# A change to a kernel

A Trainium2 kernel in raw Bass. Each change is traced through the code before it is run; then its result is given, and at the end why.

## The inputs

From the reference program:

~~~python
D_MODEL = 1024
BATCH = 1
SEQ = 256
DEPTH = 2
HEAD_DIM = 64
MIX_HALF = D_MODEL // 2
SGU_GROUPS = 4
SGU_WIDTH = MIX_HALF
SGU_GROUP_DIM = SGU_WIDTH // SGU_GROUPS
CHUNK = 128
DIFF_HEADS = MIX_HALF // (2 * HEAD_DIM)
DIFF_QK = DIFF_HEADS * 2 * HEAD_DIM
DIFF_V = DIFF_HEADS * 2 * HEAD_DIM
Q_BLOCK = 128
DIL_PAIRS = ((128, 1), (512, 4), (2048, 16))
DIL_GROUPS = len(DIL_PAIRS)
DIL_HEADS = MIX_HALF // HEAD_DIM
DIL_WIDTH = DIL_HEADS * HEAD_DIM
WIN_BLOCK = 128
CONV_WIDTH = MIX_HALF
CONV_K = 31
EVEN_IN = 2 * SGU_WIDTH + 2 * DIFF_QK + DIFF_V
ODD_IN = 2 * DIL_GROUPS * DIL_WIDTH + DIL_WIDTH + 2 * CONV_WIDTH
MIX_OUT = SGU_WIDTH + DIFF_V
N_EVEN = (DEPTH + 1) // 2
N_ODD = DEPTH // 2
N_EXPERTS = 16
N_EXPERT_GROUPS = 4
EXPERTS_PER_GROUP = N_EXPERTS // N_EXPERT_GROUPS
TOP_K = 2
EXPERT_FF = D_MODEL // 2
RMS_EPS = 1e-6
LN_EPS = 1e-5
kernel_name = 'hybrid_sgu_diffattn_dilated_conformer_moe'
~~~

The reference program's inputs, by name, type and shape:

~~~text
x: float32 [1, 256, 1024]
c: float32 [1, 1024]
norm1_g: float32 [2, 1024]
norm2_g: float32 [2, 1024]
ada_w: float32 [2, 1024, 6144]
ada_b: float32 [2, 6144]
ev_w_in: float32 [1, 1024, 2560]
ev_w_out: float32 [1, 1024, 1024]
sgu_ln_g: float32 [1, 512]
sgu_ln_b: float32 [1, 512]
sgu_w: float32 [1, 4, 128, 128]
sgu_b: float32 [1, 4, 128]
lam_q1: float32 [1, 64]
lam_k1: float32 [1, 64]
lam_q2: float32 [1, 64]
lam_k2: float32 [1, 64]
diff_subln_g: float32 [1, 128]
od_w_in: float32 [1, 1024, 4608]
od_w_out: float32 [1, 1024, 1024]
conv_w: float32 [1, 31, 512]
conv_b: float32 [1, 512]
conv_ln_g: float32 [1, 512]
conv_ln_b: float32 [1, 512]
router_w: float32 [1024, 16]
router_b: float32 [16]
moe_w_gu: float32 [2, 16, 1024, 1024]
moe_w_down: float32 [2, 16, 512, 1024]
final_g: float32 [1024]
~~~

## The kernel

This version passes the check below. Parts that the changes do not touch are left out, as marked.

~~~python
from contextlib import ExitStack
import concourse.bass as bass
from concourse import mybir
ALU = mybir.AluOpType
ACT = mybir.ActivationFunctionType
AX = mybir.AxisListType.X
F32 = mybir.dt.float32
F32R = mybir.dt.float32r
I32 = mybir.dt.int32
P = 128
D = 1024
KC = D // P
# ... lines 13 to 21 stand in the diff
LAM_INIT = 0.2
TAPS = 31
# ... lines 24 to 27 left out
C_ALL = C_RW + KC * 16
R_LNG, R_LNB, R_SUBG, R_LAM, R_RB = 0, 512, 1024, 1152, 1408
R_ALL = R_RB
# ... lines 31 to 59 stand in the diff
    return SLOTS * (GROUPS[g][1] - GROUPS[g][0])
def chunks(g, n):
# ... lines 62 to 70 left out
def t_uses(l):
    out = [("H", g, n) for g, n, k in FIRST_ROWS if k == 3]
    for b in range(BLOCKS):
        if b:
            out.append(("T", b - 1))
# ... lines 76 to 83 stand in the diff
    return l * len(Y_USES) + Y_USES.index(use) + 1
def h_at(l, *use):
# ... lines 86 to 96 left out
PRE_AT = [0, len(PRE[0]) + len(BODY[0])]
# ... lines 98 to 100 left out
        self.slot = at % PANELS
        self.before = at // PANELS
        self.landed = 16 * (self.before + 1)
        self.done = self.before + 1
def pre_place(l, item):
    return Place(PRE_AT[l] + PRE[l].index(item))
def body_place(l, item):
    return Place(BODY_AT[l] + BODY[l].index(item))
# ... lines 109 to 127 left out
def trunk(nc, x, cols, rows, router_b, ada_w, ev_w_in, ev_w_out, sgu_w, od_w_in, od_w_out, w_gu, w_down,
          final_g, out):
    ctx = ExitStack()
    with ctx:
# ... lines 132 to 145 left out
        slot_no = dist[:, 0, 0:P]
        small = sb("small", [P, 896])
        flag = sb("flag", [P, 2], I32)
        HEAD, TAIL = 7168, 5632
        scr = sb("scr", [P, HEAD])
        mod = sb("mod", [P, 2, 48])
        table = sb("table", [P, 344])
        order = sb("order", [P, 16], I32)
        rb_row = sb("rb_row", [P, 16])
        with nc.sbuf_tensor("tail", [P, TAIL], F32) as tail:
            pass
        bank = [ctx.enter_context(nc.psum_tensor(f"bank{b}", [P, 512], F32)) for b in range(8)]
# ... lines 158 to 160 left out
        def view(off, *dims, base=scr):
            n = 1
            for d in dims:
                n *= d
            if base is scr and off >= HEAD:
                base, off = tail, off - HEAD
            v = base[:, off:off + n]
            if len(dims) == 2:
# ... lines 169 to 174 stand in the diff
        ssq, rms_t, rstd = sm(8, 2), sm(10, 2), sm(12, 2)
        shift = lambda l, s, c: mod[:, l, 24 * s + c:24 * s + c + 1]
        scale = lambda l, s, c: mod[:, l, 24 * s + 8 + c:24 * s + 9 + c]
        nslope = sm(80, 2, 8)
        qscale = sm(96, 4)
# ... lines 180 to 198 left out
        oh1 = sm(552, 2, 16)
        oh2 = sm(584, 2, 16)
        gates = sm(616, 2, 16)
        no16 = sm(648, 16)
        g4 = [sm(664 + 8 * k, 2, 4) for k in range(6)]
# ... lines 204 to 210 stand in the diff
        qT = [view(0, 4, 256), view(1024, 4, 256)]
        kT = [view(2048, 4, 256), view(3072, 4, 256)]
        vv = view(4096, 2, 512)
        idx = view(7168, 256).bitcast(I32)
        uu, vg, vn = view(5120, 2, 512), view(6144, 2, 512), view(7168, 2, 512)
# ... lines 216 to 234 left out
        pg = [view(512 * k, 2, 2 * P) for k in range(2)]
        pt = [view(1024 + 512 * k, 2, 2 * P) for k in range(2)]
        hg = [view(2048 + 2048 * k, 8, 4 * SLOTS) for k in range(2)]
        actT = [view(6144 + 256 * k, 2, P) for k in range(2)]
        ysb = [hT_all[:, 512 * k:512 * k + 512] for k in range(2)]
# ... lines 240 to 249 stand in the diff
        x_in, cols_in, rows_in, rb_in, fg_in, sguw_in = (sem(n) for n in (
            "x_in", "cols_in", "rows_in", "rb_in", "fg_in", "sguw_in"))
# ... lines 252 to 261 left out
        misc_full, misc_free = sem("misc_full"), sem("misc_free")
# ... lines 263 to 276 left out
        ov_pe = [sem(f"over_pe{l}") for l in range(2)]
        ov_dve = [sem(f"over_dve{l}") for l in range(2)]
# ... lines 279 to 281 left out
        pg_built, order_ready, slots_ready, first_done = (sem(n) for n in (
# ... lines 283 to 292 left out
        gu_v = [w_gu[l].rearrange("e (h c p) m -> h e p c m", h=2, p=P) for l in range(2)]
        dn_v = [w_down[l].rearrange("e (c p) m -> e p c m", p=P) for l in range(2)]
# ... lines 295 to 301 stand in the diff
            return BLOCKS * l + b + 1
        FILLS = [[("in", n, h) for n, _ in EV_ORDER for h in range(2)] + [("out", j, t) for j in range(2) for t in range(2)],
# ... lines 304 to 309 left out
        def wait_fill(eng, l, f):
            pl = pre_place(l, FILLS[l][f][:2])
            eng.wait_ge(panel_done[pl.slot], pl.done)
# ... lines 313 to 316 left out
        def _(sp):
            def load(pl, dst, src, wait):
                if wait:
                    sp.wait_ge(panel_done[pl.slot], pl.before)
                sp.dma_start(dst, src).then_inc(panel_in[pl.slot], 16)
            def load_pre(l):
                offs = dict(EV_ORDER if l == 0 else OD_ORDER)
                for k, (kind, n) in enumerate(PRE[l]):
                    pl = Place(PRE_AT[l] + k)
                    if kind == "ada":
                        src = ada_v[l][n // 4, n % 4]
                    elif kind == "in":
                        src = (ev_v if l == 0 else od_v)[:, :, offs[n]:offs[n] + W]
                    else:
                        src = out_v[l][:, :, n * W:(n + 1) * W]
                    load(pl, panel(pl.slot), src, PRE_AT[l] + k >= PANELS)
                    if l == 0 and k == 3:
# ... lines 334 to 357 stand in the diff
                over = sp.value_load(flag[0:1, l:l + 1])
                with sp.If(over > 0):
                    end = BODY_AT[l] + len(BODY[l])
# ... lines 361 to 371 stand in the diff
                load_body(l)
                overflow(l)
        @block.gpsimd
        def _(pool):
# ... lines 376 to 378 left out
            pool.affine_select(out=ident[:, :], in_=ident[:, :], compare_op=ALU.not_equal, fill=1.0, base=0,
                               pattern=[[-1, P]], channel_multiplier=1).then_inc(consts, 1)
            pool.affine_select(out=tri[:, :], in_=ones[:, :], compare_op=ALU.is_gt, fill=0.0, base=0,
                               pattern=[[1, P]], channel_multiplier=-1).then_inc(consts, 1)
            pool.iota(no16, [[1, 16]], base=0, channel_multiplier=0,
                      allow_small_or_imprecise_dtypes=True).then_inc(consts, 1)
            for v in range(8):
                pool.memset(nslope[:, 0, v:v + 1], -(2.0 ** (-2 * (v // 2 + 1))))
                last = pool.memset(nslope[:, 1, v:v + 1], -(2.0 ** -(v + 1)))
            last.then_inc(half_step, 1)
# ... lines 389 to 395 left out
            pool.iota(idx, [[-1, 2 * P]], base=P + 256, channel_multiplier=1).then_inc(dist_i, 1)
            pool.iota(dist[:, 1, :], [[-1, 2 * P]], base=P, channel_multiplier=1,
                      allow_small_or_imprecise_dtypes=True).then_inc(const_step, 1)
            pool.wait_ge(const_step, 3)
            pool.affine_select(out=dist[:, 0, :], in_=dist[:, 1, :], compare_op=ALU.is_ge, fill=BIG, base=P,
                               pattern=[[-1, 2 * P]], channel_multiplier=1).then_inc(const_step, 1)
            pool.wait_ge(const_step, 4)
            pool.affine_select(out=dist[:, 1, :], in_=dist[:, 0, :], compare_op=ALU.is_ge, fill=BIG, base=0,
                               pattern=[[1, 2 * P]], channel_multiplier=-1).then_inc(dist_i, 1)
# ... lines 405 to 407 left out
            def root(n):
                to, of = roots[n]
                pool.wait_ge(pow_asked, n + 1)
                pool.tensor_tensor(to, of, minus_half.to_broadcast([P, of.shape[1]]), ALU.pow).then_inc(pow_done, 1)
            root(0)
            pool.wait_ge(sguw_in, 16)
            pool.affine_select(out=sgw, in_=sgw, compare_op=ALU.is_ge, fill=0.0, base=0,
                               pattern=[[0, 4], [-1, P]], channel_multiplier=1).then_inc(sguw_masked, 1)
            for n in range(1, 5):
# ... lines 417 to 422 stand in the diff
            pool.dma_start(fgrow, final_g.partition_broadcast(P)).then_inc(fg_in, 16)
            root(9)
        @block.tensor
        def _(pe):
            turn, misc = Turn(), Turn()
            def take(which):
                sems = turn_free if which is turn else misc_free
# ... lines 430 to 452 left out
            def ada_sum(acc, a, pl):
                take(misc)
                pe.wait_ge(panel_done[pl.slot], pl.done)
# ... lines 456 to 475 left out
            def fill(l, f):
                p = f // 2
                kind, name, _ = FILLS[l][f]
                pl = pre_place(l, (kind, name))
# ... lines 480 to 487 left out
                first, last = (4, 3) if conv_first else (0, KC - 1)
                half = 1 - f % 2 if conv_first else f % 2
                x_part, w = (mixT if kind == "out" else hT), panel(pl.slot)
                if f % 2 == 0:
                    pe.wait_ge(panel_in[pl.slot], pl.landed)
# ... lines 493 to 508 left out
            def attention(l, g, between):
                base = 6 * (g if l == 0 else g + 1)
# ... lines 511 to 561 left out
            def even():
                base = 0
                ada = lambda j: ada_sum(acc_even, j % 2, pre_place(0, ("ada", j)))
# ... lines 565 to 596 left out
            def odd():
# ... lines 598 to 623 left out
                ada = lambda j: (lambda: ada_sum(acc_odd, j % 2, pre_place(1, ("ada", j))))
# ... lines 625 to 656 left out
            def gather(b, ccs, slots, w):
                for c, cc in enumerate(ccs):
                    for t in range(T):
                        for x_part in (x_hi, x_lo):
                            ins = pe.matmul(b[:, c * w:(c + 1) * w], x_part[:, t, cc * P:(cc + 1) * P],
# ... lines 662 to 687 stand in the diff
                        o = (2 * k + t) * P
                        ins = pe.transpose(b[:, o:o + P], p[:, t, k * P:(k + 1) * P], ident[:, :])
                return ins
            def scatter_part(p, k, y, t, m, first, last):
                r = slice(64 * m, 64 * m + 64)
                return pe.matmul(bank[4 + 2 * t + m][:, :], p[r, k, t * P:(t + 1) * P], y[r, :], start=first, stop=last)
            def experts(l):
                def fill_y(*use):
                    if y_at(l, *use) > 1:
                        pe.wait_ge(y_free, y_at(l, *use) - 1)
                    return bank[2]
# ... lines 699 to 702 left out
                def rows(g, n, k):
                    if n == 0:
                        pe.wait_ge(p_built, mapped(l, g))
                    b = (fill_y if k == 2 else fill_t)("H", g, n)
                    gather(b, chunks(g, n), pcur[g % 2], width(g)).then_inc(h_full if k == 2 else t_full, 1)
                def rows_there(g, half):
                    for gg, n, k in sum(ROWS_AT.values(), FIRST_ROWS):
# ... lines 710 to 738 stand in the diff
                        pe.wait_ge(t_free, t_at(l, "PT", b // 2))
                    for t in range(T):
                        for m in range(2):
                            ins = scatter_part(pt[b // 2 % 2], b % 2, ysb[b % 2], t, m, b == 0, b == BLOCKS - 1)
                            if b == BLOCKS - 1:
# ... lines 744 to 747 left out
                for b in range(BLOCKS):
# ... lines 749 to 753 left out
                    for g, n, k in ROWS_AT.get(b, []):
                        rows(g, n, k)
                    if b % 2 == 1 or b == BLOCKS - 1:
                        pe.wait_ge(pg_built, built(l, b // 2))
                        slots_T(fill_t("PT", b // 2), pg[b // 2 % 2], range(2 if b % 2 else 1)).then_inc(t_full, 1)
# ... lines 759 to 766 stand in the diff
                        for m in range(4):
# ... lines 768 to 773 left out
                scatter(BLOCKS - 1)
            def overflow(l):
                pe.wait_ge(flag_ready, l + 1)
                over = pe.value_load(flag[0:1, l:l + 1])
# ... lines 778 to 802 stand in the diff
            transposes([sgw[:, g, :] for g in range(4)])
# ... lines 804 to 815 left out
        def _(act):
            turn = Turn()
            def turn_copy(dst, n):
                act.wait_ge(turn_full, turn.value(1))
                turn.tick()
                act.activation(dst, n, ACT.Copy).then_inc(turn_free, 1)
# ... lines 822 to 854 left out
            def attention(l, g, between):
                base = 6 * (g if l == 0 else g + 1)
# ... lines 857 to 935 left out
            def experts(l):
# ... lines 937 to 943 left out
                def turn_out(kind, n, dst, w):
                    act.wait_ge(t_full, t_at(l, kind, n))
                    act.activation(dst.rearrange("p a b -> p (a b)")[:, 0:w], bank[3][:, 0:w], ACT.Copy).then_inc(t_free, 1)
                rows_in_place(0, 0)
                for b in range(BLOCKS):
                    if b >= 1:
                        turn_out("T", b - 1, actT[(b - 1) % 2], 256)
                    for g, n, k in ROWS_AT.get(b, []):
                        if n % 2 == 0:
                            rows_in_place(g, n)
                    if b % 2 == 1 or b == BLOCKS - 1:
# ... lines 955 to 965 stand in the diff
                act.wait_ge(flag_ready, l + 1)
# ... lines 967 to 976 stand in the diff
            act.wait_ge(consts, 4)
# ... lines 978 to 992 left out
        def _(dve):
            misc = Turn()
            steps = [0]
            def step(ins):
                steps[0] += 1
                ins.then_inc(dve_step, 1)
                dve.wait_ge(dve_step, steps[0])
# ... lines 1000 to 1003 left out
            def ada_acc(acc, j, pl, blocks=range(KC)):
                a, w = acc[j % 2], panel(pl.slot)
                for c in blocks:
                    if c == 0:
                        dve.wait_ge(panel_in[pl.slot], pl.landed)
# ... lines 1009 to 1013 left out
                    ins.then_inc(*((ada_step, 1) if c < KC - 1 else (panel_done[pl.slot], 1)))
# ... lines 1015 to 1020 left out
            def ada_out(l, j):
                misc_in()
                ada_add(l, j, bank[7]).then_inc(misc_free, 1)
            def gate_row2_out():
                misc_in()
                dve.tensor_copy(gb[:, 1, 0:W], bank[7][:, :]).then_inc(misc_free, 1)
            def gates_out(s, halves=(0, 1)):
                for h in halves:
                    misc_in()
                    dve.tensor_copy(gb[:, s, h * W:(h + 1) * W], bank[7][:, :]).then_inc(misc_free, 1)
            ada = lambda j: ada_acc(acc_even, j, pre_place(0, ("ada", j)))
            def open_phase(ph):
                l, s = ph // 2, ph % 2
                o = C_NG + 8 * (2 * l + s)
                dve.wait_ge(misc_free, misc.n)
# ... lines 1036 to 1047 left out
            def rstd_of(ph):
                dve.wait_ge(ssq_ready, 2 * (ph + 1))
                dve.tensor_scalar(rms_t, ssq, 1.0 / D, RMS_EPS, ALU.mult, ALU.add).then_inc(pow_asked, 1)
# ... lines 1051 to 1192 left out
            def odd():
# ... lines 1194 to 1208 left out
                def taps(js):
                    for j in js:
                        for c in range(4):
                            src = glu[:, c, j:j + 256]
# ... lines 1213 to 1277 left out
                cc = qT[0].rearrange("p a b -> p (a b)").rearrange("p (h n) -> p h n", h=16)
                def weighted(g):
                    step(dve.tensor_tensor(og[:, g], og[:, g], w_od[:, g, :].unsqueeze(2).to_broadcast([P, 16, 64]), ALU.mult))
                def group_weights():
# ... lines 1282 to 1291 left out
                    dve.wait_ge(misc_free, misc.n)
# ... lines 1293 to 1296 left out
                dve.wait_ge(misc_free, misc.n)
                weighted(2)
                dve.tensor_tensor(cc, cc, og[:, 2], ALU.add).then_inc(cout_ready, 1)
# ... lines 1300 to 1310 left out
            def route(l):
# ... lines 1312 to 1314 left out
                dve.tensor_tensor(lg, logits, one2[0].unsqueeze(2).to_broadcast([P, 2, 16]), ALU.subtract)\
                   .then_inc(misc_free, 1)
                dve.wait_ge(misc_free, misc.n)
# ... lines 1318 to 1347 left out
                step(dve.tensor_reduce(one2[3], gates, AX, ALU.add))
                step(dve.reciprocal(one2[3], one2[3]))
                step(dve.tensor_tensor(rg[:, 2:4, :], gates, one2[3].unsqueeze(2).to_broadcast([P, 2, 16]), ALU.mult))
                misc_in()
# ... lines 1352 to 1395 stand in the diff
                    ins = dve.tensor_scalar(h[:, cc, 0:w], src[:, c * w:(c + 1) * w], scale(l, 1, cc), shift(l, 1, cc),
                                            ALU.mult, ALU.add)
                return ins
            def add_x(k):
                t, h = k // 2, k % 2
                xx = xs[:, t, h * W:(h + 1) * W]
                return dve.tensor_tensor(xx, bank[4 + k][:, :], xx, ALU.add)
            def experts(l):
                def activation(b):
# ... lines 1405 to 1412 stand in the diff
                def ada_end(a):
                    dve.wait_ge(t_full, t_at(0, "A", a))
                    ada_add(1, a, bank[3]).then_inc(t_free, 1)
                def rows(g, n, k):
# ... lines 1417 to 1427 stand in the diff
                    if b % 2 == 0 and b:
# ... lines 1429 to 1440 stand in the diff
                for k in range(4):
                    dve.wait_ge(tail_full, 4 * l + k + 1)
                    add_x(k).then_inc(tail_free, 1)
            def overflow(l):
                dve.wait_ge(flag_ready, l + 1)
                over = dve.value_load(flag[0:1, l:l + 1])
# ... lines 1447 to 1460 stand in the diff
                            for t in range(T):
                                ins = dve.tensor_scalar(pg[0][:, t, 0:P], slot_no, rcur[:, t:t + 1],
                                                        rg[:, 2 + t, bass.ds(e, 1)], ALU.is_equal, ALU.mult)
                            ins.then_inc(ov_dve[l], 1)
                            dve.wait_ge(ov_pe[l], p + (5 * q + 1))
                            dve.tensor_copy(pt[0][:, 0, :], bank[3][:, 0:256])
                            rows_in_place(hg[0], l, range(KC), bank[2], SLOTS).then_inc(ov_dve[l], 1)
                            dve.wait_ge(ov_act[l], a + (q + 1))
                            dve.tensor_tensor(act_t[0], bank[0][:, 256:512], sil[0], ALU.mult).then_inc(ov_dve[l], 1)
                            dve.wait_ge(ov_pe[l], p + (5 * q + 3))
                            dve.tensor_copy(actT[0].rearrange("p a b -> p (a b)"), bank[3][:, 0:256]).then_inc(ov_dve[l], 1)
                            dve.wait_ge(ov_pe[l], p + (5 * q + 4))
                            dve.tensor_tensor(ysb[0], bank[2][:, :], gb[:, 1, 0:W], ALU.mult).then_inc(ov_dve[l], 1)
                            dve.wait_ge(ov_pe[l], p + (5 * q + 5))
# ... lines 1475 to 1481 stand in the diff
            for j in range(1, 4):
                ada(j)
# ... lines 1484 to 1491 left out
            distances()
            even()
# ... lines 1494 to 1500 stand in the diff
            overflow(0)
            open_phase(2)
# ... lines 1503 to 1546 left out
~~~

## The check

Each version is built for the chip and then run in the instruction-level simulator with its race detector on. The run must end, and the outputs must be finite and agree with the reference within bounds. A version can fail by a data race, a semaphore race, a deadlock, NaN or inf, wrong values, a read of memory that it has not written, or a refusal by the build. The simulator fills memory that was never written with NaN and refuses most reads of bytes that still belong to an earlier tile.

## Change 1, to the kernel above

~~~diff
--- before.py
+++ after.py
@@ -13,9 +13,7 @@
 T = 2
 PANELS = 7
 POS = 16
-BLOCKS = POS + 1
 SLOTS = 64
-FULLEST = 9
 W = 512
 BIG = 1e34
 RMS_EPS, LN_EPS = 1e-6, 1e-5
@@ -31,29 +29,32 @@
 EV_ORDER = [("v", 512), ("q", 1024), ("k", 1536), ("vd", 2048), ("u", 0)]
 OD_ORDER = [("gate", 4096), ("a", 3584), ("v", 3072), ("q0", 0), ("k0", 1536), ("q1", 512), ("k1", 2048),
             ("q2", 1024), ("k2", 2560)]
-def position(b):
-    return b if b <= FULLEST else b - 1
-def column(b):
-    return POS if b == FULLEST + 1 else position(b)
+BLOCK = [(0,), (1,), (2, 3), (4,), (4,), (5, 6)] + [(k,) for k in range(7, 14)] + [(14, 15)]
+FIRST, SECOND = 3, 4
+RANKS = [0, 1, 13, 2, 3, 6, 7, 8, 9, 10, 11, 12, 4, 5]
+SMALL = 6
+BLOCKS = len(BLOCK)
+def columns(b):
+    return [POS] if b == SECOND else list(BLOCK[b])
+ADA_AT = {0: 0, 5: 1, 8: 2, 11: 3}
 def body_items(ada):
     out = [("X", 0), ("Y", 0), ("X", 1), ("Y", 1), ("D", 0), ("D", 1)]
     if ada:
         out.append(("A", 0))
-    for k in range(2, POS):
-        out += [("X", k), ("Y", k)]
-        if k >= 3 and k != FULLEST + 1:
-            out.append(("D", k - 1))
-        if k == FULLEST:
-            out.append(("D", k))
-        if ada and k % 4 == 1 and k > 1:
-            out.append(("A", k // 4))
-    return out + [("D", POS - 1)]
-GROUPS = [(0, 2), (2, 4), (4, 8), (8, 12), (12, 16), (16, 17)]
+    for b in range(2, BLOCKS + 1):
+        if b < BLOCKS and b != SECOND:
+            out += [("X", k) for k in BLOCK[b]] + [("Y", k) for k in BLOCK[b]]
+        if b - 1 not in (1, SECOND):
+            out += [("D", k) for k in BLOCK[b - 1]]
+        if ada and b in ADA_AT:
+            out.append(("A", ADA_AT[b]))
+    return out
+GROUPS = [(0, 2), (2, 6), (6, 10), (10, 14)]
 FIRST_ROWS = [(0, 0, 2), (0, 1, 3)]
-ROWS_AT = {0: [(1, 0, 2)], 1: [(1, 1, 2)], 2: [(2, 0, 2), (2, 1, 3)], 3: [(2, 2, 2), (2, 3, 3)], 12: [(5, 0, 2)]}
-ROWS_AT.update({4 + n: [(3, n, 2)] for n in range(4)})
-ROWS_AT.update({8 + n: [(4, n, 2)] for n in range(4)})
-SLOTS_AT = {1: 2, 2: 3, 5: 4, 9: 5}
+ROWS_AT = {0: [(1, 0, 2), (1, 1, 3)], 1: [(1, 2, 2), (1, 3, 3)]}
+ROWS_AT.update({2 + n: [(2, n, 2)] for n in range(4)})
+ROWS_AT.update({6 + n: [(3, n, 2)] for n in range(4)})
+SLOTS_AT = {1: 2, 4: 3}
 def group_of(b):
     return next(g for g, (a, z) in enumerate(GROUPS) if a <= b < z)
 def width(g):
@@ -76,8 +77,8 @@
         out += [("H", g, n) for g, n, k in ROWS_AT.get(b, []) if k == 3]
         if b % 2 == 1 or b == BLOCKS - 1:
             out.append(("PT", b // 2))
-        if l == 0 and b % 4 == 3:
-            out.append(("A", b // 4))
+        if l == 0 and b - 1 in ADA_AT:
+            out.append(("A", ADA_AT[b - 1]))
     return out + [("T", BLOCKS - 1)]
 Y_USES, T_USES = y_uses(), [t_uses(0), t_uses(1)]
 def y_at(l, *use):
@@ -169,6 +170,8 @@
                 v = v.rearrange("p (a b) -> p a b", a=dims[0])
             if len(dims) == 3:
                 v = v.rearrange("p (a b c) -> p a b c", a=dims[0], b=dims[1])
+            if len(dims) == 4:
+                v = v.rearrange("p (a b c d) -> p a b c d", a=dims[0], b=dims[1], c=dims[2])
             return v
         sm = lambda off, *dims: view(off, *dims, base=small)
         cact = sm(0, 8)
@@ -204,7 +207,6 @@
         oh = sm(712, 2, 4)
         one2 = [sm(720 + 2 * k, 2) for k in range(6)]
         cmax = sm(732, 2)
-        sel6 = sm(734, 6)
         rcur = sm(740, 2)
         lam_p = sm(762, 2, 64)
         minus_half = sm(892, 1)
@@ -240,10 +242,13 @@
         sil = [hT_all[:, 1024 + 256 * k:1280 + 256 * k] for k in range(2)]
         act_t = [hT_all[:, 1536 + 256 * k:1792 + 256 * k] for k in range(2)]
         rg = view(0, 6, 16, base=table)
-        rgs = view(96, 6, 17, base=table)
-        r6 = view(198, 6, 14, base=table)
-        ohs = view(282, 16, base=table)
-        rover = view(298, 2, 16, base=table)
+        rgs = view(96, 5, 17, base=table)
+        room = view(181, 16, base=table)
+        rover = view(197, 2, 16, base=table)
+        target = view(229, 14, base=table)
+        key, fuller = view(243, 14, base=table), view(257, 14, base=table)
+        below, chosen = view(4096, 14, 14), view(4352, 14, 14)
+        picked = view(4608, 5, 14, 14)
         fgrow = gb[:, 0, :]
         panel_in = [sem(f"panel_in{s}") for s in range(PANELS)]
         panel_done = [sem(f"panel_done{s}") for s in range(PANELS)]
@@ -295,7 +300,7 @@
         def rows4(s):
             return ring[:, s, :].rearrange("p (c m) -> p c m", c=4)
         def built(l, j):
-            return (POS // 2 + 1) * l + j + 1
+            return (BLOCKS // 2) * l + j + 1
         def mapped(l, g):
             return len(GROUPS) * l + g + 1
         def nth(l, b):
@@ -334,24 +339,20 @@
                         sp.dma_start(sgw, sgu_w[0].rearrange("g t s -> t g s")).then_inc(sguw_in, 16)
                         sp.dma_start(rb_row[:, :], router_b.partition_broadcast(P)).then_inc(rb_in, 16)
             def load_body(l):
-                e = 0
+                e = {0: 0, 1: 1}
                 for kind, k in BODY[l]:
                     pl = body_place(l, (kind, k))
                     if kind == "A":
                         load(pl, panel(pl.slot), ada_v[1][k // 4, k % 4], True)
                         continue
-                    if kind == "X":
-                        before = e
-                        if k < 2:
-                            e = k
-                        else:
-                            if k == 2:
-                                sp.wait_ge(order_ready, l + 1)
-                            e = sp.value_load(order[0:1, k:k + 1], min_val=0, max_val=POS - 1)
+                    if k not in e:
+                        if k == 2:
+                            sp.wait_ge(order_ready, l + 1)
+                        e[k] = sp.value_load(order[0:1, k:k + 1], min_val=0, max_val=POS - 1)
                     if kind == "D":
-                        src = dn_v[l][k if k < 2 else e if k in (FULLEST, POS - 1) else before]
+                        src = dn_v[l][e[k]]
                     else:
-                        src = gu_v[l][0 if kind == "X" else 1, e]
+                        src = gu_v[l][0 if kind == "X" else 1, e[k]]
                     load(pl, rows4(pl.slot), src, True)
             def overflow(l):
                 sp.wait_ge(flag_ready, l + 1)
@@ -361,11 +362,11 @@
                     for at in range(end - PANELS, end):
                         sp.wait_ge(panel_done[at % PANELS], at // PANELS + 1)
                     with sp.Fori(0, POS) as e:
-                        sp.wait_ge(ov_pe[l], e * 15 + 1)
+                        sp.wait_ge(ov_pe[l], e * 20 + 1)
                         sp.dma_start(rows4(0), gu_v[l][0, e]).then_inc(ov_in[l], 16)
                         sp.dma_start(rows4(1), gu_v[l][1, e]).then_inc(ov_in[l], 16)
                         sp.dma_start(rows4(2), dn_v[l][e]).then_inc(ov_in[l], 16)
-                    sp.wait_ge(ov_pe[l], 15 * POS)
+                    sp.wait_ge(ov_pe[l], 20 * POS)
             sp.dma_start(col[:, :], cols).then_inc(cols_in, 16)
             for l in range(2):
                 load_pre(l)
@@ -417,6 +418,9 @@
                 root(n)
             pool.iota(slot_no.rearrange("p (a b) -> p a b", a=2), [[0, 2], [1, SLOTS]], base=1, channel_multiplier=0,
                       allow_small_or_imprecise_dtypes=True).then_inc(slots_ready, 1)
+            for at, n, base in ((0, 2, 0), (2, 1, 13), (3, 2, 2), (5, 7, 6), (12, 2, 4)):
+                pool.iota(target[:, at:at + n], [[1, n]], base=base, channel_multiplier=0,
+                          allow_small_or_imprecise_dtypes=True).then_inc(slots_ready, 1)
             for n in range(5, 9):
                 root(n)
             pool.wait_ge(flag_ready, 2)
@@ -662,26 +666,33 @@
                                             slots[:, t, 0:w], start=(t == 0 and x_part is x_hi),
                                             stop=(t == T - 1 and x_part is x_lo))
                 return ins
-            def gate_up(b, h, w, first, last):
+            def gate_up(b, h, ws, first, last):
+                r, done = SLOTS // len(ws), []
                 for c in range(4):
-                    for u in range(2):
-                        for m in range(2):
-                            ins = pe.matmul(b[64 * m:64 * m + 64, 256 * u:256 * u + 256], h[:, c, :],
-                                            w[:, c, 512 * u + 256 * m:512 * u + 256 * m + 256],
-                                            start=(first and c == 0 and u == 0), stop=(last and c == 3),
-                                            skip_group_check=True)
-                return ins
+                    for m in range(2):
+                        for i, w in enumerate(ws):
+                            o = 64 * m + r * i
+                            wm = w[:, c, :].rearrange("p (u m f) -> p u m f", u=2, m=2)[:, :, m, :]
+                            ins = pe.matmul(b[o:o + r, :].rearrange("p (u f) -> p u f", u=2), h[:, c, r * i:r * i + r], wm,
+                                            start=(first and c == 0), stop=(last and c == 3), skip_group_check=True)
+                            if c == 3 and m == 1:
+                                done.append(ins)
+                return done
             def act_T(b, act):
                 for jj in range(2):
                     ins = pe.transpose(b[:, jj * P:(jj + 1) * P], act[:, jj * P:(jj + 1) * P], ident[:, :])
                 return ins
-            def down(b, aT, w):
+            def down(b, aT, ws):
+                r, done = SLOTS // len(ws), []
                 for cc in range(4):
                     for m in range(2):
-                        ins = pe.matmul(b[64 * m:64 * m + 64, :], aT[:, cc % 2, 64 * (cc // 2):64 * (cc // 2) + 64],
-                                        w[:, cc, W * m:W * m + W], start=(cc == 0), stop=(cc == 3),
-                                        skip_group_check=True)
-                return ins
+                        for i, w in enumerate(ws):
+                            o, a = 64 * m + r * i, 64 * (cc // 2) + r * i
+                            ins = pe.matmul(b[o:o + r, :], aT[:, cc % 2, a:a + r], w[:, cc, W * m:W * m + W],
+                                            start=(cc == 0), stop=(cc == 3), skip_group_check=True)
+                            if cc == 3 and m == 1:
+                                done.append(ins)
+                return done
             def slots_T(b, p, ks):
                 for k in ks:
                     for t in range(T):
@@ -710,29 +721,33 @@
                         if gg == g and chunks(g, n)[0] // 4 == half:
                             pe.wait_ge(*((y_free, y_at(l, "H", g, n)) if k == 2 else (t_free, t_at(l, "H", g, n))))
                 def up(b, half):
-                    g, k = group_of(b), position(b)
-                    pl = body_place(l, ("XY"[half], k))
-                    pe.wait_ge(panel_in[pl.slot], pl.landed)
+                    g = group_of(b)
+                    places = [body_place(l, ("XY"[half], k)) for k in BLOCK[b]]
+                    for pl in places:
+                        pe.wait_ge(panel_in[pl.slot], pl.landed)
                     if half == 0 and b >= 2:
                         pe.wait_ge(act_ready, nth(l, b - 2))
                     if b == GROUPS[g][0]:
                         rows_there(g, half)
                     o = SLOTS * (b - GROUPS[g][0])
-                    ins = gate_up(bank[b % 2], hg[g % 2][:, 4 * half:4 * half + 4, o:o + SLOTS],
-                                  rows4(pl.slot), half == 0, half == 1)
-                    if b != FULLEST:
-                        ins.then_inc(panel_done[pl.slot], 1)
+                    done = gate_up(bank[b % 2], hg[g % 2][:, 4 * half:4 * half + 4, o:o + SLOTS],
+                                   [rows4(pl.slot) for pl in places], half == 0, half == 1)
+                    if b != FIRST:
+                        for ins, pl in zip(done, places):
+                            ins.then_inc(panel_done[pl.slot], 1)
                     elif half == 1:
-                        ins.then_inc(first_done, 1)
+                        done[0].then_inc(first_done, 1)
                 def turn_act(b):
                     pe.wait_ge(act_ready, nth(l, b))
                     act_T(fill_t("T", b), act_t[b % 2]).then_inc(t_full, 1)
                 def result(b):
-                    pl = body_place(l, ("D", position(b)))
+                    places = [body_place(l, ("D", k)) for k in BLOCK[b]]
                     pe.wait_ge(t_free, t_at(l, "T", b))
-                    pe.wait_ge(panel_in[pl.slot], pl.landed)
-                    down(fill_y("D", b), actT[b % 2], rows4(pl.slot)).then_inc(*(
-                        (first_done, 1) if b == FULLEST else (panel_done[pl.slot], 1)))
+                    for pl in places:
+                        pe.wait_ge(panel_in[pl.slot], pl.landed)
+                    done = down(fill_y("D", b), actT[b % 2], [rows4(pl.slot) for pl in places])
+                    for ins, pl in zip(done, places):
+                        ins.then_inc(first_done if b == FIRST else panel_done[pl.slot], 1)
                 def scatter(b):
                     pe.wait_ge(y_free, y_at(l, "D", b))
                     if b % 2 == 0:
@@ -759,8 +774,8 @@
                     up(b, 1)
                     if b >= 1:
                         result(b - 1)
-                    if l == 0 and b % 4 == 3:
-                        a = b // 4
+                    if l == 0 and b - 1 in ADA_AT:
+                        a = ADA_AT[b - 1]
                         pl = body_place(0, ("A", a))
                         tb = fill_t("A", a)
                         pe.wait_ge(panel_done[pl.slot], pl.done)
@@ -778,25 +793,25 @@
                 with pe.If(over > 0):
                     pe.wait_ge(tail_free, 4 * (l + 1))
                     with pe.Fori(0, POS) as e:
-                        d = e * 21
-                        for q in range(3):
+                        d = e * 28
+                        for q in range(4):
                             pe.wait_ge(ov_dve[l], d + (7 * q + 2))
                             slots_T(bank[3], pg[0], range(1))
                             gather(bank[2], range(KC), pcur[0], SLOTS).then_inc(ov_pe[l], 1)
                             pe.wait_ge(ov_dve[l], d + (7 * q + 3))
                             pe.wait_ge(ov_in[l], e * 48 + 48)
-                            gate_up(bank[0], hg[0][:, 0:4, 0:SLOTS], rows4(0), True, False)
-                            gate_up(bank[0], hg[0][:, 4:8, 0:SLOTS], rows4(1), False, True).then_inc(ov_pe[l], 1)
+                            gate_up(bank[0], hg[0][:, 0:4, 0:SLOTS], [rows4(0)], True, False)
+                            gate_up(bank[0], hg[0][:, 4:8, 0:SLOTS], [rows4(1)], False, True)[0].then_inc(ov_pe[l], 1)
                             pe.wait_ge(ov_dve[l], d + (7 * q + 4))
                             act_T(bank[3], act_t[0]).then_inc(ov_pe[l], 1)
                             pe.wait_ge(ov_dve[l], d + (7 * q + 5))
-                            down(bank[2], actT[0], rows4(2)).then_inc(ov_pe[l], 1)
+                            down(bank[2], actT[0], [rows4(2)])[0].then_inc(ov_pe[l], 1)
                             pe.wait_ge(ov_dve[l], d + (7 * q + 6))
                             for t in range(T):
                                 for m in range(2):
                                     ins = scatter_part(pt[0], 0, ysb[0], t, m, True, True)
                             ins.then_inc(ov_pe[l], 1)
-                    pe.wait_ge(ov_dve[l], 21 * POS)
+                    pe.wait_ge(ov_dve[l], 28 * POS)
             pe.wait_ge(consts, 2)
             norm_T(0, lambda: [ada_sum(acc_even, j % 2, pre_place(0, ("ada", j))) for j in range(4)])
             pe.wait_ge(sguw_masked, 1)
@@ -955,11 +970,12 @@
                         turn_out("PT", b // 2, pt[b // 2 % 2], 512 if b % 2 else 256)
                     if b >= 2:
                         act.wait_ge(act_ready, nth(l, b - 2))
-                    if b == FULLEST:
+                    if b == FIRST:
                         act.wait_ge(first_done, 2 * l + 1)
                     else:
-                        pl = body_place(l, ("Y", position(b)))
-                        act.wait_ge(panel_done[pl.slot], pl.done)
+                        for k in BLOCK[b]:
+                            pl = body_place(l, ("Y", k))
+                            act.wait_ge(panel_done[pl.slot], pl.done)
                     act.activation(sil[b % 2], bank[b % 2][:, 0:256], ACT.Silu).then_inc(sil_ready, 1)
                 turn_out("T", BLOCKS - 1, actT[(BLOCKS - 1) % 2], 256)
             def overflow(l):
@@ -967,10 +983,10 @@
                 over = act.value_load(flag[0:1, l:l + 1])
                 with act.If(over > 0):
                     with act.Fori(0, POS) as e:
-                        for q in range(3):
-                            act.wait_ge(ov_pe[l], e * 15 + (5 * q + 2))
+                        for q in range(4):
+                            act.wait_ge(ov_pe[l], e * 20 + (5 * q + 2))
                             act.activation(sil[0], bank[0][:, 0:256], ACT.Silu).then_inc(ov_act[l], 1)
-                    act.wait_ge(ov_dve[l], 21 * POS)
+                    act.wait_ge(ov_dve[l], 28 * POS)
             act.dma_start(xs[:, :, :], x.rearrange("(t p) d -> p t d", p=P)).then_inc(x_in, 16)
             act.dma_start(row, rows.partition_broadcast(P)).then_inc(rows_in, 16)
             act.wait_ge(cols_in, 16)
@@ -1352,44 +1368,53 @@
                 step(dve.scalar_tensor_tensor(out=rg[:, 0:2, :], in0=bank[7][:, 0:32].rearrange("p (t e) -> p t e", t=2),
                                               scalar=1.0, in1=oh1, op0=ALU.add, op1=ALU.mult))
                 slot_map(pcur[0], rg, 0)
-                dve.tensor_copy(rg[:, 4, :], bank[7][:, 32:48]).then_inc(misc_free, 1)
+                dve.tensor_copy(rg[:, 5, :], bank[7][:, 32:48]).then_inc(misc_free, 1)
                 dve.wait_ge(misc_free, misc.n)
-                slot_gates(pg[0], rg, 0)
-                dve.tensor_copy(rg[:, 5, :], no16)
-                counts = rg[:, 4, 2:16]
-                low = no16[:, 2:16]
-                step(dve.tensor_reduce(cmax[:, 0:1], counts, AX, ALU.max))
-                step(dve.tensor_scalar(ohs[:, 2:16], counts, cmax[:, 0:1], 64.0, ALU.is_lt, ALU.mult))
-                step(dve.tensor_tensor(ohs[:, 2:16], ohs[:, 2:16], low, ALU.add))
-                step(dve.tensor_reduce(cmax[:, 1:2], ohs[:, 2:16], AX, ALU.min))
-                step(dve.tensor_scalar(ohs, no16, cmax[:, 1:2], None, ALU.is_equal))
-                step(dve.tensor_tensor(r6, rg[:, :, 2:16], ohs[:, 2:16].unsqueeze(1).to_broadcast([P, 6, 14]), ALU.mult))
-                step(dve.tensor_reduce(sel6, r6, AX, ALU.add))
-                others = ohs[:, 2:16].unsqueeze(1).to_broadcast([P, 6, 14])
-                step(dve.tensor_tensor(r6, rg[:, :, 2:16], r6, ALU.subtract))
-                step(dve.tensor_tensor(rgs[:, :, 2:16], rg[:, :, FULLEST:FULLEST + 1].to_broadcast([P, 6, 14]), others, ALU.mult))
-                step(dve.tensor_tensor(rgs[:, :, 2:16], rgs[:, :, 2:16], r6, ALU.add))
+                dve.tensor_copy(rg[:, 4, :], no16)
+                step(dve.scalar_tensor_tensor(out=key, in0=rg[:, 5, 2:16], scalar=16.0, in1=no16[:, 2:16],
+                                              op0=ALU.mult, op1=ALU.add))
+                step(dve.tensor_tensor(below, key.unsqueeze(1).to_broadcast([P, 14, 14]),
+                                       key.unsqueeze(2).to_broadcast([P, 14, 14]), ALU.is_lt))
+                step(dve.tensor_reduce(fuller, below, AX, ALU.add))
+                step(dve.tensor_tensor(chosen, fuller.unsqueeze(1).to_broadcast([P, 14, 14]),
+                                       target.unsqueeze(2).to_broadcast([P, 14, 14]), ALU.is_equal))
+                step(dve.tensor_tensor(picked, rg[:, 0:5, 2:16].unsqueeze(2).to_broadcast([P, 5, 14, 14]),
+                                       chosen.unsqueeze(1).to_broadcast([P, 5, 14, 14]), ALU.mult))
+                step(dve.tensor_reduce(rgs[:, :, 2:16], picked, AX, ALU.add))
+                dve.tensor_copy(order[:, 2:16], rgs[:, 4, 2:16]).then_inc(order_ready, 1)
+                fullest = BLOCK[FIRST][0]
+                dve.tensor_copy(rgs[:, 2:4, POS], rgs[:, 2:4, fullest])
+                step(dve.tensor_scalar(rgs[:, 0:2, POS], rgs[:, 0:2, fullest], -float(SLOTS), None, ALU.add))
                 slot_map(pcur[1], rgs, 1)
-                step(dve.tensor_copy(rgs[:, :, FULLEST], sel6))
-                dve.tensor_copy(order[:, 2:16], rgs[:, 5, 2:16]).then_inc(order_ready, 1)
-                dve.tensor_copy(rgs[:, 2:4, 16], sel6[:, 2:4])
-                step(dve.tensor_scalar(rgs[:, 0:2, 16], sel6[:, 0:2], -float(SLOTS), None, ALU.add))
-                step(dve.tensor_scalar(ohs, ohs, -float(SLOTS), -float(SLOTS), ALU.mult, ALU.add))
-                step(dve.tensor_tensor(rover, rg[:, 0:2, :], ohs.unsqueeze(1).to_broadcast([P, 2, 16]), ALU.add))
-                step(dve.tensor_tensor(ohs, ohs, rg[:, 4, :], ALU.add))
-                step(dve.tensor_reduce(cmax[:, 0:1], ohs, AX, ALU.max))
+            def capacity(l):
+                dve.memset(room, -float(SLOTS))
+                step(dve.tensor_scalar(key, fuller, 13.0, -2.0, ALU.is_ge, ALU.mult))
+                step(dve.scalar_tensor_tensor(out=key, in0=fuller, scalar=float(SMALL), in1=key, op0=ALU.is_lt, op1=ALU.add))
+                step(dve.tensor_scalar(room[:, 2:16], key, SLOTS / 2.0, -float(SLOTS), ALU.mult, ALU.add))
+                step(dve.tensor_tensor(rover, rg[:, 0:2, :], room.unsqueeze(1).to_broadcast([P, 2, 16]), ALU.add))
+                step(dve.tensor_tensor(room, room, rg[:, 5, :], ALU.add))
+                step(dve.tensor_reduce(cmax[:, 0:1], room, AX, ALU.max))
                 dve.tensor_scalar(flag[:, l:l + 1], cmax[:, 0:1], 0.0, None, ALU.is_gt).then_inc(flag_ready, 1)
             def slot_map(dst, table, g):
-                for k, c in enumerate(column(b) for b in range(*GROUPS[g])):
-                    for t in range(T):
-                        ins = dve.tensor_scalar(dst[:, t, k * SLOTS:(k + 1) * SLOTS], slot_no[:, 0:SLOTS],
-                                                table[:, t, c:c + 1], None, ALU.is_equal)
+                for k, b in enumerate(range(*GROUPS[g])):
+                    cs = columns(b)
+                    r = SLOTS // len(cs)
+                    for i, c in enumerate(cs):
+                        o = k * SLOTS + r * i
+                        for t in range(T):
+                            ins = dve.tensor_scalar(dst[:, t, o:o + r], slot_no[:, 0:r], table[:, t, c:c + 1], None,
+                                                    ALU.is_equal)
                 ins.then_inc(p_built, 1)
             def slot_gates(dst, table, j):
-                for k, c in enumerate(column(b) for b in range(2 * j, min(2 * j + 2, BLOCKS))):
-                    for t in range(T):
-                        ins = dve.tensor_scalar(dst[:, t, k * P:(k + 1) * P], slot_no, table[:, t, c:c + 1],
-                                                table[:, 2 + t, c:c + 1], ALU.is_equal, ALU.mult)
+                twice = slot_no.rearrange("p (a n) -> p a n", a=2)
+                for k, b in enumerate((2 * j, 2 * j + 1)):
+                    cs = columns(b)
+                    r = SLOTS // len(cs)
+                    for i, c in enumerate(cs):
+                        for t in range(T):
+                            d = dst[:, t, k * P:(k + 1) * P].rearrange("p (a n) -> p a n", a=2)[:, :, r * i:r * i + r]
+                            ins = dve.tensor_scalar(d, twice[:, :, 0:r], table[:, t, c:c + 1], table[:, 2 + t, c:c + 1],
+                                                    ALU.is_equal, ALU.mult)
                 ins.then_inc(pg_built, 1)
             def rows_in_place(h, l, ccs, src, w):
                 for c, cc in enumerate(ccs):
@@ -1405,8 +1430,12 @@
                     dve.wait_ge(sil_ready, nth(l, b))
                     dve.tensor_tensor(act_t[b % 2], bank[b % 2][:, 256:512], sil[b % 2], ALU.mult).then_inc(act_ready, 1)
                 def result(b):
-                    pl = body_place(l, ("D", position(b)))
-                    dve.wait_ge(*((first_done, 2 * l + 2) if b == FULLEST else (panel_done[pl.slot], pl.done)))
+                    if b == FIRST:
+                        dve.wait_ge(first_done, 2 * l + 2)
+                    else:
+                        for k in BLOCK[b]:
+                            pl = body_place(l, ("D", k))
+                            dve.wait_ge(panel_done[pl.slot], pl.done)
                     dve.tensor_tensor(ysb[b % 2], bank[2][:, :], gb[:, 1, 0:W], ALU.mult).then_inc(y_free, 1)
                 def ada_part(a, blocks):
                     ada_acc(acc_experts, a, body_place(0, ("A", a)), blocks)
@@ -1417,11 +1446,15 @@
                     dve.wait_ge(*((h_full, h_at(l, "H", g, n)) if k == 2 else (t_full, t_at(l, "H", g, n))))
                     rows_in_place(hg[g % 2], l, chunks(g, n), bank[k], width(g)).then_inc(y_free if k == 2 else t_free, 1)
                 rows(0, 1, 3)
+                slot_gates(pg[0], rg, 0)
+                capacity(l)
                 for b in range(BLOCKS):
                     if b >= 1:
                         activation(b - 1)
                     if b >= 2:
                         result(b - 2)
+                    if l == 0 and b - 2 in ADA_AT:
+                        ada_end(ADA_AT[b - 2])
                     for g, n, k in ROWS_AT.get(b, []):
                         if n % 2 == 1:
                             rows(g, n, k)
@@ -1429,12 +1462,10 @@
                         slot_gates(pg[b // 2 % 2], rgs, b // 2)
                     if b in SLOTS_AT:
                         slot_map(pcur[SLOTS_AT[b] % 2], rgs, SLOTS_AT[b])
-                    if l == 0 and b % 4 == 3:
-                        ada_part(b // 4, range(4, KC))
-                    if l == 0 and b and b % 4 == 0:
-                        ada_end(b // 4 - 1)
-                    if l == 0 and b % 4 == 2 and b < BLOCKS - 1:
-                        ada_part(b // 4, range(4))
+                    if l == 0 and b - 1 in ADA_AT:
+                        ada_part(ADA_AT[b - 1], range(4, KC))
+                    if l == 0 and b in ADA_AT:
+                        ada_part(ADA_AT[b], range(4))
                 activation(BLOCKS - 1)
                 result(BLOCKS - 2)
                 result(BLOCKS - 1)
@@ -1447,14 +1478,14 @@
                 with dve.If(over > 0):
                     dve.wait_ge(tail_free, 4 * (l + 1))
                     with dve.Fori(0, POS) as e:
-                        p, a = e * 15, e * 3
-                        for q in range(3):
+                        p, a = e * 20, e * 4
+                        for q in range(4):
                             if q == 0:
                                 ins = dve.tensor_copy(rcur, rover[:, :, bass.ds(e, 1)].rearrange("p t e -> p (t e)"))
                             else:
                                 ins = dve.tensor_scalar(rcur, rcur, -float(SLOTS), None, ALU.add)
                             ins.then_inc(ov_dve[l], 1)
-                            dve.wait_ge(ov_dve[l], e * 21 + (7 * q + 1))
+                            dve.wait_ge(ov_dve[l], e * 28 + (7 * q + 1))
                             for t in range(T):
                                 dve.tensor_scalar(pcur[0][:, t, 0:SLOTS], slot_no[:, 0:SLOTS], rcur[:, t:t + 1], None,
                                                   ALU.is_equal)
@@ -1475,7 +1506,7 @@
                             for k in range(4):
                                 ins = add_x(k)
                             ins.then_inc(ov_dve[l], 1)
-                    dve.wait_ge(ov_dve[l], 21 * POS)
+                    dve.wait_ge(ov_dve[l], 28 * POS)
             rstd_of(0)
             dve.wait_ge(cact_ready, 1)
             ada(0)
@@ -1494,7 +1525,7 @@
             open_phase(1)
             norm(1)
             dve.wait_ge(rb_in, 16)
-            dve.wait_ge(slots_ready, 1)
+            dve.wait_ge(slots_ready, 6)
             route(0)
             experts(0)
             dve.wait_ge(tail_free, 4)
~~~

### Trace

1. Hunks in order.
- Constants: BLOCKS becomes 14, FULLEST goes.
- BLOCK, RANKS and ADA_AT are new, and `body_items`, GROUPS, ROWS_AT and SLOTS_AT are rewritten: all but RANKS set the 7-panel ring order, `hg`/`pcur` groups and ADA times.
- `t_uses`: A follows `b - 1 in ADA_AT` (bank 3).
- `view` gains a 4-dim case; `sel6` goes.
- `table` is re-cut; `below`, `chosen` and `picked` sit in `scr`.
- `built` uses 7 per layer.
- SP: experts come from a dict `e`; overflow counts go from 15 to 20.
- Pool: five iotas into `target`, each incrementing `slots_ready`.
- PE: `gate_up` and `down` take one or two weight panels; `up` and `result` wait on and release several panels; overflow runs four rounds.
- ACT: waits on every Y panel of a block.
- DVE: `route` ranks by count, `capacity` is split off, `slot_map` and `slot_gates` handle halves; ADA times and overflow counts change; `slots_ready` waits for 6.

2. BLOCK has 6 + 7 + 1 = 14 entries, and GROUPS covers 0..13. Positions 0..15 each occur once, except 4, which is in blocks 3 and 4. `columns(4)` gives column 16. No printed line still uses `position`, `column` or `FULLEST`.

3. Ring, layer 0: can a load wait on a panel released only later? The order is 0 X0, Y0, X1, Y1, D0, D1, 6 A0, 7 X2, X3, Y2, Y3, 11 X4, Y4, 13 D2, D3, 15 D4, 16 X5, X6, Y5, Y6, 20 A1, 21 X7, Y7, 23 D5, D6, and so on.
   - `up(3)` needs places 11 and 12, hence the release of 4 and 5: D0 at PE trip 1, D1 at trip 2.
   - `up(5)` needs up to 19, hence 12 (Y4), released by `up(4)`.
   - `up(6)` needs 22, hence 15 (D4), released by `result(4)` at trip 5.
   - At the end, X14 X15 Y14 Y15 are 45..48 and need 38..41. Place 41 is A3, finished by DVE at b=12, and PE itself waits for it at trip 12. D13..D15 at 49..51 need 42..44, released by trip 13.
   - Layer 1 has no A: Y5 and Y6 at 17 and 18 need 10 and 11 (X4, Y4), released at trip 4.
   No cycle.

4. ADA: DVE does blocks 0..3 of A1 at b=5. A1 is place 20, and the loads up to it need releases only up to 13, which precede `activation(4)`. PE sums at trip 6, and `ada_end(1)` runs at DVE b=7. PE's T(6) at trip 7 needs bank 3 freed by that `ada_end`; ahead of it are `activation(6)` and `result(5)`, both fed by PE trip 6. A3 falls at 11, 12 and 13, inside the loop. `t_uses` puts A after PT in the same trip, as PE does. A0 and A2 share an accumulator, and `ada_end(0)` at b=2 precedes A2 at b=8. The storage of `acc_experts` stands in lines left out.

5. Shared panels of position 4: `up(3)` releases nothing and increments `first_done` at half 1 through `done[0]`; `up(4)` releases X4 and Y4. `result(3)` makes `first_done` 2l+2, `result(4)` releases D4. ACT waits for 2l+1 and DVE for 2l+2, in PE's issue order. One increment meets each.

6. Matmul legality. With r=32, outputs begin at partitions 0, 32, 64 and 96. The Trainium skill's tensor-engine page permits exactly these starts. The new right operand is u=2 by f=256, 512 columns, and the output is one 2 KiB bank. Does `start` of one piece erase another's bits? The PSUM page says clearing covers the bank times the written quadrants; pieces occupy whole, separate quadrants, and u is now in one instruction. `first and c == 0` therefore clears each piece once. `done` collects the c=3, m=1 matmul per panel, the last read of that panel, since matmuls complete in program order.

7. Layout: `wm` picks 512u+256m+f, as before. `act_T` puts the slot at column 64·(cc//2)+32i+s, which `down` slices as `a`. Output row 64m+32i+s equals the column that `slot_gates` fills through its (a n) view, with slot values 1..32 from `twice[:, :, 0:r]`. Half blocks agree end to end.

8. Ranking. `below[i,j]` is key[j] < key[i], so `fuller` is the ascending rank, unique because key = 16·count + number. Pool writes `target`: at 0: 0,1; 2: 13; 3: 2,3; 5: 6..12; 12: 4,5. That is RANKS; position 4 gets rank 13. Small ranks 0..5 land at positions 2,3,5,6,14,15, precisely the paired ones. `slots_ready` totals 1+5 = 6 and DVE waits for 6.

9. Are all `rgs` cells written before being read? Columns 2..15 come from `picked`, column 16 from `fullest` (rows 0..3). Columns 0 and 1 are never read, since groups and gates of j=0 use `rg`. rg row 4 comes from `no16` and rg row 5 from bank 7 behind the `misc_free` wait. Each result consumed by the next instruction carries `step`; the unstepped copies into rg row 4 and rgs column 16 have a stepped instruction between writer and reader. The `picked` operands have three free dimensions, matching the vector page's 3-D patterns.

10. Table sizes: rgs 96..181, room to 197, rover to 229, target to 243, key to 257, fuller to 271, under 344. `picked` ends at 4608+980 = 5588, inside `hg[1]` (4096..6144). Who writes `hg[1]` next? ACT and DVE, after PE's group-1 gather, which waits for `p_built` from `slot_map(pcur[1], rgs, 1)`, issued after the last read of `picked`. Earlier tenants such as `vv` feed the mixing output that the norm ahead of `route` depends on. Other aliases are in lines left out.

11. `pcur`/`hg` reuse: group 2 overwrites `pcur[0]` at DVE b=1, after `rows(0, 1, 3)` saw the last group-0 gather. Group 3 overwrites `pcur[1]` at b=4, after `rows(1,3,3)` at b=1. Group-2 rows enter `hg[0]` from trip 2, after `up(1)`; group-3 rows enter `hg[1]` from trip 6, after `up(5)`. `slot_gates` runs j=0, then 1..6 at b=2..12: seven, equal to `built`.

12. Capacity: small gives 32−64 = −32, fullest −128, the others −64, matching the slots provided. Overflow is at most 224, and four rounds of 64 cover it. Seven DVE, five PE and one ACT increments per round give 28, 20 and 4, and every printed wait uses these. SP's multiples match.

13. SP now keeps up to 14 loaded expert numbers in the dict `e`, where two names held them before. The register limit is not printed and the Trainium skill does not say, so this remains a build uncertainty rather than a finding.

14. No fault was found. The riskiest new access is the `picked` scratch inside `hg[1]`, closed by `ins.then_inc(p_built, 1)` after the reduction; remaining doubts are unseen aliases and SP registers. The forecast is a pass.

Verdict before the run: it passes the check (chance of passing: 75 in 100).

### Result

The version passed the check.

## Why change 1 passed

A near version deadlocked:

~~~text
DeadlockException: Deadlock detected!
simulate(): machine quiescent with 57 timeline(s) still parked — deadlock:
  core 0 I-1132: parked on SemWait { wait: SyncWait { sync_type: semaphore, id: 192, ant_name: Some("pow_asked"), wait_mode: sem_ge_imm, wait_value: Some(7), wait_reg: None }, receive_overhead_ns: 35 }
  core 0 I-2041: parked on SemWait { wait: SyncWait { sync_type: semaphore, id: 191, ant_name: Some("t_free"), wait_mode: sem_ge_imm, wait_value: Some(14), wait_reg: None }, receive_overhead_ns: 29 }
[cut]
~~~

From that version to this one:

~~~diff
--- before.py
+++ after.py
@@ -1454,4 +1454,6 @@
                     if b >= 2:
                         result(b - 2)
+                    if l == 0 and b - 2 in ADA_AT:
+                        ada_end(ADA_AT[b - 2])
                     for g, n, k in ROWS_AT.get(b, []):
                         if n % 2 == 1:
@@ -1463,6 +1465,4 @@
                     if l == 0 and b - 1 in ADA_AT:
                         ada_part(ADA_AT[b - 1], range(4, KC))
-                    if l == 0 and b - 2 in ADA_AT:
-                        ada_end(ADA_AT[b - 2])
                     if l == 0 and b in ADA_AT:
                         ada_part(ADA_AT[b], range(4))
~~~

The fragile place is bank 3 at the second ADA column. Counting `t_uses(0)`, `("A", 1)` is use 14 and `("T", 6)` use 15. So PE's `turn_act(6)` must see `t_free` at 14, an increment made by DVE's `ada_end(1)` at b=7. The same trip has `ROWS_AT[7] = [(3, 1, 2)]`; n is odd, so DVE's `rows` waits for `h_full`, filled by PE's gather in trip 7.

Here `ada_end(ADA_AT[b - 2])` stands before the rows loop. Ahead of it are only `activation(6)` and `result(5)`, both fed by PE's trip 6.

In the near version it stood after that loop. PE waited for `ada_end(1)` before gathering (3, 1), and DVE waited for that gather before `ada_end(1)`. The message's `t_free`, `wait_value: Some(14)`, fits exactly. I-2041 is likely PE's fill of T(6); the wait for `pow_asked` at 7 is likely Pool's `root(6)`, stranded downstream. DVE's own wait is cut, and the bodies of `fill_t` and `turn_act`'s call site are left out. ADA 0, 2 and 3 escape: b=2 has only n=0, b=10 and b=13 have no rows. The deciding rule comes from code: each engine runs its waits in program order.

On a chip. No chip run of this version is shown, and a pass in the simulator leaves that open.

The trace in hindsight. The forecast was right. Step 4 decided it: it saw that "PE's T(6) at trip 7 needs bank 3 freed by that `ada_end`" and named `activation(6)` and `result(5)` as all that stands ahead. It did not say that `rows(3, 1, 2)` follows in the same trip, which is what makes the position matter.

The recounts hold: places 20, 41 and 45 to 51, the ranks, table end 271, `picked` end 5588, seven `slot_gates`, 28, 20 and 4.

Steps 4 and 10 rest partly on left-out lines (storage of `acc_experts`, other aliases); the pass settles both for the simulator. Step 13's doubt about SP registers is settled: the version built. Whether the run entered the overflow branch is not printed.

To carry over. When a release of a shared PSUM bank is moved within one engine's loop, list every wait ahead of it in that trip and check that the other engine can feed each without first needing that release.
